# A change to a kernel

A Trainium2 kernel in raw Bass for eight cores. Each change is traced through the code before it is run; then its result is given, and at the end why.

## The inputs

From the reference program:

~~~python
D_MODEL = 4096
BATCH = 1
SEQ = 8192
DEPTH = 1
HEAD_DIM = 128
N_Q_HEADS = D_MODEL // HEAD_DIM
N_KV_HEADS = max(N_Q_HEADS // 4, 1)
GROUP = N_Q_HEADS // N_KV_HEADS
ATTN_WIDTH = N_Q_HEADS * HEAD_DIM
KV_WIDTH = N_KV_HEADS * HEAD_DIM
WINDOW = 128
BLOCK = 128
ROPE_THETA = 500000.0
ROT_DIM = HEAD_DIM // 4
CONV_WIDTH = D_MODEL
CONV_K = 3
RMS_EPS = 1e-6
Q_END = ATTN_WIDTH
K_END = Q_END + KV_WIDTH
V_END = K_END + KV_WIDTH
AG_END = V_END + ATTN_WIDTH
CB_END = AG_END + CONV_WIDTH
CC_END = CB_END + CONV_WIDTH
CX_END = CC_END + CONV_WIDTH
CG_END = CX_END + CONV_WIDTH
MA_END = CG_END + D_MODEL
MB_END = MA_END + D_MODEL
IN_COLS = MB_END
kernel_name = "hybrid_gated_swa_shortconv_encoder"
def setup_inputs(seed: int = 0) -> dict:
    key = jax.random.key(seed)
    ks = jax.random.split(key, 12)
    f32 = jnp.float32
    x = jax.random.normal(ks[0], (BATCH, SEQ, D_MODEL), f32)
    norm_pre = 1.0 + 0.05 * jax.random.normal(ks[1], (DEPTH, D_MODEL), f32)
    w_in = jax.random.normal(ks[2], (DEPTH, D_MODEL, IN_COLS), f32) * D_MODEL ** -0.5
    b_merge = 0.1 * jax.random.normal(ks[3], (DEPTH, 2 * D_MODEL), f32)
    attn_sink = 0.5 * jax.random.normal(ks[4], (DEPTH, N_Q_HEADS), f32)
    conv_w = jax.random.normal(ks[5], (DEPTH, CONV_K, CONV_WIDTH), f32) * CONV_K ** -0.5
    conv_b = 0.05 * jax.random.normal(ks[6], (DEPTH, CONV_WIDTH), f32)
    w_attn_out = jax.random.normal(ks[7], (DEPTH, ATTN_WIDTH, D_MODEL), f32) * ATTN_WIDTH ** -0.5
    w_conv_out = jax.random.normal(ks[8], (DEPTH, CONV_WIDTH, D_MODEL), f32) * CONV_WIDTH ** -0.5
    w_out = jax.random.normal(ks[9], (DEPTH, D_MODEL, D_MODEL), f32) * D_MODEL ** -0.5
    norm_post = 1.0 + 0.05 * jax.random.normal(ks[10], (DEPTH, D_MODEL), f32)
    return {"x": x, "norm_pre": norm_pre, "w_in": w_in, "b_merge": b_merge,
            "attn_sink": attn_sink, "conv_w": conv_w, "conv_b": conv_b,
            "w_attn_out": w_attn_out, "w_conv_out": w_conv_out, "w_out": w_out,
            "norm_post": norm_post}
~~~

## The kernel

This version passes the check below. Parts that the changes do not touch are left out, as marked.

~~~python
import numpy as np
import ml_dtypes
from contextlib import ExitStack
import concourse.bass as bass
import concourse.mybir as mybir
from concourse.bass_utils import run_bass_kernel_spmd
F32 = mybir.dt.float32
BF16 = mybir.dt.bfloat16
F16 = mybir.dt.float16
AF = mybir.ActivationFunctionType
ALU = mybir.AluOpType
AX = mybir.AxisListType
D = 4096
S = 8192
NCORES = 8
TOK = S // NCORES
EXT = TOK + 256
KC = D // 128
NQH = 32
NKVH = 8
EPS = 1e-6
SCALE = 128 ** -0.5
NSLOT = 4
NMB = 8
T_Q, T_K, T_V, T_AG, T_CB, T_CC, T_CX, T_CG, T_MA, T_MB = 0, 32, 40, 48, 80, 112, 144, 176, 208, 240
N_IN = 272
SCRATCH = 8192
SB_CONST = SCRATCH + 128
SB_RING = SB_CONST + 6784
SB_SU = SB_RING + NSLOT * 8192
SB_SLOT = SB_SU + 12288
COLS = 514
SLOT = 16 * COLS * 2
SB_X0 = SB_SLOT + 7 * SLOT
SB_X1 = SB_X0 + SLOT
SB_SN = SB_X1 + SLOT
SB_TL = SB_SN + 2 * 2080
SB_END = 229344
class Sig:
    def __init__(self, handle, events, step=1):
        self.h = handle
        self.step = step
        self.at = {k: step * (i + 1) for i, k in enumerate(events)}
        self.n = 0
    def on(self, event):
        self.n += self.step
        assert self.at[event] == self.n, event
        return self.h
def build_nc():
    nc = bass.Bass("TRN2", target_bir_lowering=False, dynamic_dma_scratch_size=SCRATCH)
    din = lambda name, shape, dt=F32: nc.dram_tensor(name, shape, dt, kind="ExternalInput").ap()
# ... lines 52 to 60 left out
    gpost_d = din("gpost", [128, D])
    gpre_d = din("gpre", [1, D])
    identb_d = din("identb", [128, 128], BF16)
    identh_d = din("identh", [128, 128], F16)
    masks_d = din("masks", [128, 3 * 772], BF16)
    cos_d = din("cosT", [48, EXT])
    sin_d = din("sinT", [48, EXT])
    out_d = nc.dram_tensor("out", [TOK, D], F32, kind="ExternalOutput").ap()
    dscr = lambda name, shape, dt: nc.dram_tensor(name, shape, dt, kind="Internal").ap()
    q_sp = dscr("q_sp", [NQH, 128, TOK], BF16)
    k_sp = dscr("k_sp", [NKVH, 128, EXT], BF16)
    v_sp = dscr("v_sp", [NKVH, 128, EXT], BF16)
    a_sp = dscr("a_sp", [KC, 128, TOK], F32)
    c_sp = dscr("c_sp", [KC, 128, TOK], F32)
    ag_sp = dscr("ag_sp", [2, 2, 128, 16, 512], F16)
    cb_sp = dscr("cb_sp", [2, 2, 128, 16, 512], BF16)
    ga_sp = dscr("ga_sp", [KC, 128, TOK], F32)
    gb_sp = dscr("gb_sp", [KC, 128, TOK], F32)
    ma_sp = dscr("ma_sp", [KC, 128, TOK], F32)
    m_sp = dscr("m_sp", [2, 128, 16, 512], BF16)
    wo_h = dscr("wo_h", [KC, 128, D], F16)
    with ExitStack() as es:
        at = lambda name, shape, dt, off: nc.alloc_sbuf_tensor_at(name, shape, dt, offset=off)
        sig = lambda name, events, step=1: Sig(es.enter_context(nc.semaphore(name)), list(events), step)
        dsig = lambda name, events: sig(name, events, 16)
        def region(base, end=SB_END):
            pos = [base]
            def take(name, shape, dt):
                n = 4 if dt == F32 else 2
                for s_ in shape[1:]:
                    n *= s_
                t = at(name, shape, dt, pos[0])
                pos[0] += (n + 31) // 32 * 32
                assert pos[0] <= end, name
                return t
            return take
        P = region(SB_CONST, SB_RING)
        bm = P("bm_s", [128, 64], F32)
        sinkb = P("sink_s", [128, NQH], F32)
        convw = P("convw_s", [128, 3 * KC], F32)
        convb = P("convb_s", [128, KC], F32)
        identb = P("identb_s", [128, 128], BF16)
        identh = P("identh_s", [128, 128], F16)
        sinks = P("sinks_s", [128, NQH], F32)
        masks = P("masks_s", [128, 3 * 772], BF16)
        ssq = P("ssq_s", [128, 64], F32)
        rso = P("rso_s", [128, 32], F32)
        st = P("st_s", [128, 48], F32)
        ring = [at("wr%d" % i, [128, D], F16, SB_RING + i * 8192) for i in range(NSLOT)]
        ps = es.enter_context(nc.psum_tensor("ps", [128, 4096], F32))
        banks = [ps[:, i * 512:(i + 1) * 512] for i in range(8)]
        bbf = [banks[i][:].bitcast(BF16) for i in range(8)]
        bhf = [banks[i][:].bitcast(F16) for i in range(8)]
        T1, T2, T4 = (at("t%d" % n, [128, 16, 128], F16, SB_SU + i * 4096) for i, n in enumerate((1, 2, 4)))
        snapA = at("snapA", [128, 513], F32, SB_SN)
        snapB = at("snapB", [128, 513], F32, SB_SN + 2080)
        where = {n: SB_SLOT + i * SLOT for i, n in enumerate(("Q11", "Q12", "Q21", "Q22", "G1", "G2", "G4", "X0", "X1"))}
        hq = lambda n: at("h" + n, [128, 16, COLS], F16, where[n])
        hs = {n: hq(n) for n in ("Q11", "Q12", "Q21", "Q22", "G1", "G2", "G4")}
        hM = [[hs["Q11"], hs["Q12"]], [hs["Q21"], hs["Q22"]]]
        SRC = [{"A11": hs["Q11"], "A12": hs["Q12"], "A22": hs["Q22"], "S1": hs["G1"], "S2": hs["G2"], "S3": hs["Q21"],
                "S4": hs["G4"], "A21": hs["Q21"]}]
        AT1 = {"A11": "Q11", "A12": "Q12", "A21": "X0", "A22": "X1", "S1": "G2", "S2": "G1", "S3": "X0", "S4": "Q21"}
        AT2 = {"A11": "Q11", "A12": "Q12", "A21": "G4", "A22": "Q22", "S1": "G1", "S2": "G2", "S3": "G4", "S4": "X0"}
        for tag, dt, places in (("a", F16, AT1), ("b", BF16, AT2)):
            made = {n: at(tag + n, [128, 16, 512], dt, where[n]) for n in sorted(set(places.values()))}
            SRC.append({r: made[n] for r, n in places.items()})
        MAT = [["Q21", "Q12"], ["X1", "Q11"]]
        mM = [[at("m" + n, [128, 16, 512], BF16, where[n]) for n in row] for row in MAT]
        xt = [at("xt%d" % i, [128, D], F32, where[n]) for i, n in enumerate(("G4", "G1", "G2"))]
        g1 = xt[2][0:1, :]
        hH = at("hH", [128, KC, 256], F16, SB_X0)
        junk = hH[:, :, 0:128]
        gbc = at("gbc", [128, D], F32, SB_X1)
        hnb = [at("hnb%d" % i, [128, D], F16, off) for i, off in enumerate((SB_SU, SB_TL))]
        sgst = [at("sgst%d" % i, [128, TOK], F32, off) for i, off in enumerate((SB_SU + 8192, SB_TL + 8192))]
        ones = at("ones", [1, 128], F32, SB_TL + 12288)
        qst = [at("qst%d" % i, [128, 512], BF16, SB_TL + i * 1024) for i in range(4)]
        hst = at("hst", [128, 512], BF16, SB_TL + 4096)
        P = region(SB_X1, SB_SN)
        cosT = P("cosT_s", [48, EXT], F32)
        sinT = P("sinT_s", [48, EXT], F32)
        rt = P("rt", [48, 512], F32)
        rsw = P("rsw", [48, 512], F32)
        u_s = at("u", [128, 1026], F32, SB_X0)
        c0t = at("c0t", [128, TOK], F32, SB_X0 + 4128)
        cc1 = at("cc1", [128, 513], F32, SB_X0 + 8224)
        c2t = [at("c2t%d" % i, [128, TOK], F32, SB_X1 + i * 4096) for i in range(2)]
        P = region(SB_X0, SB_X1)
        sM = [P("sM%d" % i, [128, 2, 385], F32) for i in range(2)]
        pT = [P("pT%d" % i, [128, 768], BF16) for i in range(2)]
        nm = P("nm", [128, 8], F32)
        den = P("den", [128, 8], F32)
        rden = P("rden", [128, 8], F32)
        qT = [at("qT%d" % i, [128, 4, 256], BF16, SB_X0 + 10304 + i * 2048) for i in range(2)]
        pb16 = [at("pb%d" % i, [128, 384], BF16, SB_X1 + i * 768) for i in range(6)]
        kT = [at("kT%d" % i, [128, EXT], BF16, SB_X1 + 8192 + i * 2560) for i in range(2)]
        vtok = [at("vtok%d" % i, [128, 10, 128], BF16, SB_X1 + off) for i, off in enumerate((13312, 4608))]
        s2 = ps[:, 4 * 512:6 * 512].rearrange("p (b n) -> p b n", n=512)
        tile4 = lambda name: [at("%s%d" % (name, i), [128, 512], F32, SB_TL + i * 2048) for i in range(4)]
        cl, go, al, gl, gb = (tile4(n) for n in ("cl", "go", "al", "gl", "gb"))
        cbo = [at("cbo%d" % i, [128, 512], BF16, SB_TL + 8192 + i * 1024) for i in range(2)]
        ago = [at("ago%d" % i, [128, 2, 256], F32, SB_TL + 10240 + i * 2048) for i in range(2)]
        agq = [at("agq%d" % i, [128, 512], F16, SB_TL + 8192 + i * 1024) for i in range(4)]
        ma = [at("ma%d" % i, [128, 512], F32, SB_TL + 8192 + i * 2048) for i in range(3)]
        mo = [at("mo%d" % i, [128, 512], BF16, SB_TL + 14336 + i * 1024) for i in range(2)]
        oA = [at("oA%d" % i, [128, D], F32, where[n]) for i, n in enumerate(("G4", "Q22", "G1", "G2", "X1", "Q11"))]
        gpc = [at("gpc%d" % i, [128, 512], F32, SB_CONST + 1536 + i * 2048) for i in range(2)]
        ojunk = at("ojunk", [128, 256], BF16, SB_CONST + 1536 + 4096)
        ojunk2 = at("ojunk2", [128, 512], BF16, SB_SU + 10240)
        sq = at("sq", [128, 8, 16], F32, SB_TL + 16384)
        half_of = lambda n, base: at(n, [128, 16, 256], BF16, base)
        oS = {"S1": half_of("oS1", where["X0"]), "S2": half_of("oS2", where["X0"] + 8192),
              "S3": half_of("oS3", SB_TL), "S4": half_of("oS4", SB_TL + 8192)}
        x6, x7 = at("x6", [128, D], F32, SB_TL), at("x7", [128, D], F32, where["X0"])
        tb = at("tb", [128, 16, 256], F16, SB_SU)
        snap5 = at("snap5", [128, 512], F32, SB_SU + 8192)
        def o_operand(h, r):
            if r[0] == "S":
                return oS[r][:]
            u, k = int(r[1]) - 1, int(r[2]) - 1
            return mM[h][k][:, :, u * 256:u * 256 + 256]
        TROW = lambda tt: (tt + 4) % 8 * 128
        o_piece = lambda tt, a, n: oA[tt % 6][:, a:a + n]
        PT, KIND = [], []
        for kind, other, js in (("V", "V", range(0, NKVH, 2)), ("K", "K", range(0, NKVH, 2)), ("Q", "Q", range(0, NQH, 2)),
                                ("CC", "CX", range(KC)), ("CB", "CG", range(KC)), ("MA", "MA", range(0, KC, 2)),
                                ("AG", "AG", range(0, KC, 2)), ("MB", "MB", range(NMB, KC, 2)),
                                ("WA", "WA", range(0, KC, 2)), ("WB", "WB", range(0, KC, 2))):
            for j in js:
                PT.append(((kind, j), (other, j + 1 if kind == other else j)))
                KIND.append(kind)
        NPAIR = len(PT)
        FIRST = {kind: KIND.index(kind) for kind in KIND}
        P_K, P_Q, P_CC, P_CB, P_MA = (FIRST[k] for k in ("K", "Q", "CC", "CB", "MA"))
        P_AG, P_MB, P_WA, P_WB = (FIRST[k] for k in ("AG", "MB", "WA", "WB"))
        PHASE = lambda p: 0 if p < P_WA else 1 if p < P_WB else 2
        of = lambda *kinds: [p for p in range(NPAIR) if KIND[p] in kinds]
        GATES = of("MA", "MB")
        W = [("MB", j) for j in range(NMB)] + [name for pair in PT for name in pair]
        n_pool = len(W)
        W += [("WO", k, q) for k in range(16) for q in range(4)]
        place = {name: n for n, name in enumerate(W)}
        tile_of = {"AG": T_AG, "K": T_K, "V": T_V, "Q": T_Q, "MB": T_MB, "MA": T_MA, "CC": T_CC, "CX": T_CX,
                   "CB": T_CB, "CG": T_CG}
        def weights_of(name):
            kind, j = name
            return w_a[j] if kind == "WA" else w_b[j] if kind == "WB" else w_in[tile_of[kind] + j]
        MULS = "1265734"
        CLOSE = (P_WA - 1, P_WB - 1, NPAIR - 1)
        O_BLOCKS = [1, 2, 3, 4, 5, 6, 7, 12, 13, 14]
        CLASSIC = [k for k in range(16) if k not in O_BLOCKS]
        def o_products(k):
            first = [] if k - 1 in O_BLOCKS else [(("o", k), "1")]
            after = [(("o", k + 1), "1")] if k + 1 in O_BLOCKS else []
            return first + [(("o", k), m) for m in "25637"] + after + [(("o", k), "4")]
        def products(p):
            seq = [] if p in CLOSE else [(p, "1"), (p, "2")]
            if p + 1 in CLOSE:
                seq += [(p + 1, "1"), (p + 1, "2")]
            return seq + [(p, m) for m in MULS[2:]]
        ROLE = {"1": "A11", "2": "A12", "6": "S2", "5": "S1", "7": "S3", "3": "S4", "4": "A22"}
        HF = [(0, 0), (1, 1), (0, 1), (1, 0)]
        HALVES = [slice(0, 512), slice(512, 1024)]
        def acc(p, which):
            if KIND[p] == "CC":
                base = {"a": (1024, 0)[p % 2], "b": 2048, "c": 3072}[which]
                return ps[:, base + 256:base + 769]
            return banks[{"a": (3, 0)[p % 2], "b": 5 if p in CLOSE else 1, "c": 2}[which]]
        def quarter_of(p, i):
            return (acc(p, "b"), snapA[:, 0:512], acc(p, "c"), acc(p, "a"))[i]
        NU = 16 * NKVH
        NSL = NU + 4
        slots_in = lambda p: [3 * (p - P_CB) + i if 0 <= 3 * (p - P_CB) + i < NSL else None for i in range(3)]
        ORDER = list(range(1, 9)) + [9, 0]
        PARTS = [{1: 4, 2: 4, 9: 1, 0: 1}.get(t, 2) for t in ORDER]
        GBANK = lambda h, c: h if c < 2 else (4, 5, 0, 1)[h]
        EBANK = lambda n, g: 4 + g if n < 6 else 6 + g % 2
        GPAIR = [None] * 4 + [(6, 7), (0, 1), (2, 3), (4, 5)]
        SNAPS_O = []
        for k in O_BLOCKS:
            SNAPS_O += [] if k - 1 in O_BLOCKS else [(("o", k), "1")]
            SNAPS_O += [(("o", k), "5"), (("o", k), "6")] + ([(("o", k + 1), "1")] if k + 1 in O_BLOCKS else [])
        EVICT = []
        for k in range(16):
            EVICT += [(k, i, u) for i in (0, 2, 1, 3) for u in range(2)] if k in O_BLOCKS else [(k, t) for t in range(4)]
        o_last = lambda k: (k, 3, 1) if k in O_BLOCKS else (k, 3)
        o_before = lambda k: O_BLOCKS[O_BLOCKS.index(k) - 1]
        S_FIRST = [k for k in O_BLOCKS if k in (1, 12)]
        o_bank = lambda k, which: banks[4 * ((k + 1) % 2) + "abc".index(which)]
        O_HALF = lambda k: 1 - k // 8
        ld_ident = dsig("ld_ident", [0])
        ld_bm = dsig("ld_bm", [0])
        ld_gpre = dsig("ld_gpre", [0])
        ld_x = [[dsig("ld_x%d_%d" % (b, p), [n for n in range(b, 10, 3) if p < PARTS[n]]) for p in range(PARTS[b])]
                for b in range(3)]
        ld_w = [dsig("ld_w%d" % i, [n for n in range(n_pool) if n % NSLOT == i]) for i in range(NSLOT)]
        ld_wh = [dsig("ld_wh%d" % i, [0]) for i in range(NSLOT)]
        ld_wo = [dsig("ld_wo%d" % i, [n for n in range(n_pool, len(W)) if n % NSLOT == i]) for i in range(NSLOT)]
        ld_const = dsig("ld_const", range(5))
        ld_tabs = dsig("ld_tabs", range(2))
        ld_gpost = [dsig("ld_gpost%d" % i, range(i, 16, 2)) for i in range(2)]
        spill = [dsig("spill%d" % i, range(i, NMB, 2)) for i in range(2)]
        st_h = dsig("st_h", [(p, f) for p in range(P_Q) for f in range(2)])
        ld_k = [dsig("ld_k%d" % i, range(i, NKVH, 2)) for i in range(2)]
        ld_v = [dsig("ld_v%d" % i, range(i, NKVH, 2)) for i in range(2)]
        ld_qt = [dsig("ld_qt%d" % i, range(i, NU // 4, 2)) for i in range(2)]
        st_a = [dsig("st_a%d" % i, range(NU // 4)) for i in range(2)]
        st_c = [dsig("st_c%d" % i, range(i, KC, 2)) for i in range(2)]
        st_cb = [dsig("st_cb%d" % i, range(P_CB, P_MA)) for i in range(2)]
        ld_t = [dsig("ld_t%d" % i, list(range(P_CB + i // 2, P_MA, 2)) + of("AG", "WA", "WB")) for i in range(4)]
        st_t = [dsig("st_t%d" % i, list(range(P_CC)) + list(range(P_MA, P_WB))) for i in range(4)]
        NQB = 4 * (NPAIR - P_WB)
        ld_ma = [dsig("ld_ma%d" % i, range(i, NQB, 3)) for i in range(3)]
        st_m = [dsig("st_m%d" % i, range(NQB // 2 + i, NQB - 8, 2)) for i in range(2)]
        ld_q = {r: dsig("ld_" + r, [(f, k) for f in (1, 2) for k in range(1 if r[1] == "1" else 4)]) for r in ("A11", "A12", "A21", "A22")}
        ready_q = lambda f, r: ld_q[r].at[f, 0 if r[1] == "1" else 3]
        ld_m = [dsig("ld_m%d" % h, [0]) for h in range(2)]
        wo_cast = dsig("wo_cast", range(KC))
        gb_mm = sig("gb_mm", range(4))
        turned = sig("turned", [(n, g) for n in range(10) for g in range(4)])
        half_done = sig("half_done", range(4))
        done = sig("tile_done", [n for n, name in enumerate(W) if n < NMB or name[0] == "WO" and name[1] in CLASSIC[:-1] and name[2] < 3])
        prod = sig("prod", [x for p in range(NPAIR) for x in products(p)] + [x for k in O_BLOCKS for x in o_products(k)])
        halo_mm = sig("halo_mm", range(P_Q))
        s_done = sig("s_done", range(NU))
        t_done = sig("t_done", range(NU))
        v_done = sig("v_done", range(NU))
        o_mm = sig("o_mm", [(k, t) for k in CLASSIC for t in range(4)])
        squared = sig("squared", [(n, p) for n in range(10) for p in range(PARTS[n])])
        rooted = sig("rooted", range(10))
        hT_act = sig("hT_act", [(n, g) for n in range(10) for g in (0, 2)])
        gB_act = sig("gB_act", [(0, 0), (1, 0), (0, 1), (1, 1), (2, 0), (2, 1), (3, 0), (3, 1)]
                     + [(j, 1) for j in range(4, NMB)])
        snap = sig("snap", [(p, m) for p in range(NPAIR) for m in "165"] + SNAPS_O)
        ev = [sig("ev%d" % i, of("V", "K", "Q", "MA", "MB")) for i in range(4)]
        halo_ev = sig("halo_ev", range(P_Q))
        silu = [sig("silu%d" % i, of("CB", "AG") if i in (1, 2) else of("AG")) for i in range(4)]
        p_exp = sig("p_exp", range(NU))
        p_norm = sig("p_norm", range(NU))
        pT_ev = sig("pT_ev", range(NU))
        c_mid = sig("c_mid", range(KC))
        o_sq = sig("o_sq", EVICT)
        o_root = sig("o_root", range(8))
        ones_set = sig("ones_set", [0])
        gbc_set = sig("gbc_set", range(4))
        sq_sum = sig("sq_sum", range(8))
        mean_sq = sig("mean_sq", range(10))
        inv_rms = sig("inv_rms", range(10))
        normed = sig("normed", [(n, p) for n in range(10) for p in range(PARTS[n])])
        hT_dve = sig("hT_dve", [(n, g) for n in range(10) for g in (1, 3)])
        sink_set = sig("sink_set", [-1] + list(range(NKVH)))
        rsw_set = sig("rsw_set", [0])
        comb = sig("comb", [(f, r) for f in range(3) for r in (("S1", "S2", "S4", "S3") if f == 0 else
                                                               ("S1", "S2", "S3", "S4"))]
                   + [("o", h, r) for h in (1, 0)[:len(S_FIRST)] for r in ("S1", "S2", "S4", "S3")])
        halo_comb = sig("halo_comb", [0, 1, 2, 3, "S1", "S2", "S4", "S3"])
        t12 = sig("t12", [(p, n) for p in range(NPAIR) for n in (1, 2)] + [(("o", k), n) for k in O_BLOCKS for n in (1, 2)])
        t3 = sig("t3", list(range(NPAIR)) + [("o", k) for k in O_BLOCKS])
        t4 = sig("t4", list(range(NPAIR)) + [("o", k) for k in O_BLOCKS])
        csum = sig("csum", [(p, i) for p in range(NPAIR) for i in range(3)] + [(("o", k), i) for k in O_BLOCKS for i in (0, 2, 1)])
        fin = [sig("fin%d" % i, of("K", "Q", "CB", "AG", "WA", "WB")) for i in range(4)]
        ROT = []
        for p in range(P_K, P_CC):
            ROT += [(p - 1, 3)] if p > P_K else []
            ROT += [(p, "h0"), (p, "h1")] if p < P_Q else []
            ROT += [(p, 0), (p, 1), (p, 2)]
        ROT.append((P_CC - 1, 3))
        halo_rd = sig("halo_rd", [(p, f) for p in range(P_K, P_Q) for f in range(2)])
        rot_half = sig("rot_half", [(r, i) for r in ROT for i in range(2)])
        rot_done = sig("rot_done", ROT)
        u_set = sig("u_set", [(p, h) for p in of("CC") for h in range(2)])
        c_1 = sig("c_1", range(KC))
        c_2 = sig("c_2", range(KC))
        masked = sig("masked", range(NU))
        maxed = sig("maxed", range(NU))
        recip = sig("recip", range(NU))
        a_out = sig("a_out", range(NU))
        m_out = sig("m_out", range(NQB))
        o_sum = sig("o_sum", range(8))
        o_mean = sig("o_mean", range(8))
        o_inv = sig("o_inv", range(8))
        o_scaled = sig("o_scaled", EVICT)
        sq_zero = sig("sq_zero", [0])
        xbuf = {}
        FIRST_HALF = [(tt, p) for p in range(4) for tt in (0, 1)] + [(tt, p) for tt in (2, 3) for p in range(4)]
        for n, (tt, p) in enumerate(FIRST_HALF):
            a = 2048 + n % 2 * 1024
            xbuf[tt, p] = (oA[4 + n % 4 // 2][:, a:a + 1024], n % 4)
        for p in range(4):
            for tt, t, n in ((4, oA[2], 6), (5, oA[3], 7), (6, x6, 8), (7, x7, 9)):
                xbuf[tt, p] = (t[:, p * 1024:(p + 1) * 1024], n)
        PIECES = lambda tt: [(p, a, 512 if tt == 7 and p == 3 else 1024)
                             for p in range(4) for a in range(p * 1024, (p + 1) * 1024, 512 if tt == 7 and p == 3 else 1024)]
        ld_xr = [dsig("ld_xr%d" % b, FIRST_HALF[b::4] if b < 4 else range(4) if b < 8 else [0]) for b in (0, 1, 2, 3, 6, 7, 8, 9)]
        x_ready = lambda tt, p: (ld_xr[xbuf[tt, p][1]], (tt, p)) if tt < 4 else (ld_xr[tt], 3 if tt < 6 else 0)
        o_fin = sig("o_fin", [(tt, p * 1024) for tt, p in FIRST_HALF] + [(tt, a) for tt in range(4, 8) for p, a, n in PIECES(tt)])
        st_o = [[dsig("st_o%d_%d" % (tt, p), [a for q, a, n in PIECES(tt) if q == p]) for p in range(4)]
                for tt in range(2)]
        st_r = [dsig("st_r%d" % tt, [a for p, a, n in PIECES(tt)] if tt < 7 else
                     sorted([a for p, a, n in PIECES(7)], key=lambda a: a // 1024 % 2 == 0)) for tt in range(2, 8)]
        def used(p, i):
            kind = KIND[p]
            if kind in ("V", "MA", "MB"):
                return ev[i], p
            if kind == "CC":
                return (csum, (p, 0)) if i == 0 else (u_set, (p, 0 if i == 2 else 1))
            return fin[i], p
        def wait_used(e, p, i):
            sem, event = used(p, i)
            e.wait_ge(sem.h, sem.at[event])
# ... lines 372 to 442 left out
        def unit_at(s, back):
            return s - back if 0 <= s - back < NU else None
# ... lines 445 to 598 left out
            def turn_both():
                yield from pe_turn(e, 6)
                yield from pe_turn(e, 7)
# ... lines 602 to 630 left out
                def steps(t, i):
                    n = place["WO", k, i]
                    wt = ring[n % NSLOT][:].rearrange("p (k n) -> p k n", n=256)
                    for kt in range(16):
                        yield e.matmul(banks[base + t][:, i // 2 * 256:i // 2 * 256 + 256],
                                       mM[half][i % 2][:, kt, t * 128:t * 128 + 128], wt[:, kt, :],
                                       start=(i == 0 and kt == 0), stop=(i % 2 == 1 and kt == 15), skip_group_check=True)
# ... lines 638 to 740 left out
        def turned_out(n, g):
            b, t = EBANK(n, g), ORDER[n]
            ks = slice(g * 8, (g + 1) * 8)
            if t in (0, 9):
                dst = hH[:, ks, 0:128] if t == 0 else hH[:, ks, 128:256]
            else:
                dst = hM[(t - 1) // 4][g // 2][:, g % 2 * 8:g % 2 * 8 + 8, (t - 1) % 4 * 128:(t - 1) % 4 * 128 + 128]
            return dst, bhf[b][:, :].rearrange("p (k d) -> p k d", d=128)
        def act_turned(e, n):
            for g in (0, 2):
                dst, src = turned_out(n, g)
                e.wait_ge(turned.h, turned.at[n, g])
                if n == 9 and g == 0:
                    e.wait_ge(squared.h, squared.at[9, 0])
                e.activation(dst, src, AF.Copy).then_inc(hT_act.on((n, g)), 1)
# ... lines 756 to 813 left out
        def wait_quarter(e, p, i):
            if i == 3:
                e.wait_ge(prod.h, prod.at[p, "4"])
            else:
                e.wait_ge(csum.h, csum.at[p, i])
        def act_stage(e, p, i):
            wait_quarter(e, p, i)
            if p:
                e.wait_ge(st_t[i].h, st_t[i].at[p - 1])
            elif i == 0:
                e.wait_ge(turned.h, turned.at[9, 3])
            e.activation(qst[i][:], quarter_of(p, i), AF.Copy).then_inc(ev[i].on(p), 1)
        def act_halo(e, p):
            e.wait_ge(halo_mm.h, halo_mm.at[p])
            if p:
                e.wait_ge(st_h.h, st_h.at[p - 1, 1])
            e.activation(hst[:], banks[4 + p % 2], AF.Copy).then_inc(halo_ev.on(p), 1)
# ... lines 831 to 843 left out
        def act_silu(e, p, i):
            wait_quarter(e, p, i)
            x = quarter_of(p, i)
            e.activation(x, x, AF.Silu).then_inc(silu[i].on(p), 1)
        def act_conv_mid(e, c):
            e.wait_ge(u_set.h, u_set.at[P_CC + c, 0])
            e.wait_ge(u_set.h, u_set.at[P_CC + c, 1])
            if c:
                e.wait_ge(c_2.h, c_2.at[c - 1])
            else:
                e.wait_ge(halo_comb.h, halo_comb.at["S3"])
            e.activation(c0t[:], u_s[:, 1:1025], AF.Identity, bias=convb[:, c:c + 1],
                         scale=convw[:, KC + c:KC + c + 1]).then_inc(c_mid.on(c), 1)
# ... lines 857 to 887 left out
        def scalar(e):
# ... lines 889 to 917 left out
            def root(tt):
                e.wait_ge(o_mean.h, o_mean.at[tt])
                e.activation(rso[:, 16 + tt:17 + tt], rso[:, 8 + tt:9 + tt], AF.Sqrt).then_inc(o_root.on(tt), 1)
            def square(k, t, src, event, cols):
                tt, c = O_HALF(k) * -4 + 4 + t, k % 8
                if event != EVICT[0]:
                    e.wait_ge(o_sq.h, o_sq.at[EVICT[EVICT.index(event) - 1]])
                else:
                    e.wait_ge(sq_zero.h, 1)
                junk2 = ojunk2 if cols == slice(0, 2) else ojunk
                e.activation(junk2[:], src, AF.Square, accum_out=sq[:, tt, 2 * c + cols.start:2 * c + cols.start + 1]).then_inc(
                    o_sq.on(event), 1)
            def classic(k):
                base = 4 * ((k + 1) % 2)
                for t in range(4):
                    e.wait_ge(o_mm.h, o_mm.at[k, t])
                    square(k, t, banks[base + t][:], (k, t), slice(0, 2))
                    if k == 15:
                        root(4 + t)
            def squares(k, i):
                h, f = HF[i]
                ok = ("o", k)
                if i == 3:
                    e.wait_ge(prod.h, prod.at[ok, "4"])
                else:
                    e.wait_ge(csum.h, csum.at[ok, i])
                src = (o_bank(k, "b"), snap5[:], o_bank(k, "c"), o_bank(k, "a"))[i]
                for u in range(2):
                    square(k, 2 * h + u, src[:, u * 256:u * 256 + 256], (k, i, u), slice(f, f + 1))
# ... lines 947 to 963 left out
            for k in range(16):
# ... lines 965 to 969 left out
                else:
# ... lines 971 to 976 left out
                    squares(k, 1)
                    if k + 1 in O_BLOCKS:
                        o_snapshot(k + 1, "1")
                    squares(k, 3)
            for p, a, n in PIECES(7):
                if p % 2:
                    e.wait_ge(o_fin.h, o_fin.at[7, a])
                    e.dma_start(out=out_d[TROW(7):TROW(7) + 128, a:a + n], in_=o_piece(7, a, n)).then_inc(st_r[5].on(a), 16)
        def dve_normed(e, n):
# ... lines 986 to 1005 left out
        def dve_turned(e, n):
            for g in (1, 3):
                dst, src = turned_out(n, g)
                e.wait_ge(turned.h, turned.at[n, g])
                if n == 9 and g == 1:
                    e.wait_ge(squared.h, squared.at[9, 0])
                e.tensor_copy(dst, src).then_inc(hT_dve.on((n, g)), 1)
# ... lines 1013 to 1052 left out
        def pair_weights(p):
            n1, n2 = NMB + 2 * p, NMB + 2 * p + 1
            return n1, n2, ring[n1 % NSLOT], ring[n2 % NSLOT]
# ... lines 1056 to 1067 left out
        def dve_t3(e, p):
            n1, n2, w1, w2 = pair_weights(p)
            if p < P_Q:
                e.wait_ge(halo_mm.h, halo_mm.at[p])
            e.tensor_tensor(w2[:, 0:2048], w2[:, 2048:4096], w2[:, 0:2048], ALU.subtract).then_inc(t3.on(p), 1)
        def dve_t4(e, p):
            n1, n2, w1, w2 = pair_weights(p)
            if p:
                e.wait_ge(prod.h, prod.at[p - 1, "4"])
            else:
                e.wait_ge(spill[0].h, spill[0].at[NMB - 2])
            e.wait_ge(t12.h, t12.at[p, 2])
            e.tensor_tensor(flat(T4), w1[:, 2048:4096], flat(T2), ALU.subtract).then_inc(t4.on(p), 1)
# ... lines 1081 to 1091 left out
        def dve_c22(e, p):
            n = 513 if KIND[p] == "CC" else 512
            e.wait_ge(prod.h, prod.at[p, "7"])
            e.wait_ge(snap.h, snap.at[p, "5"])
            e.tensor_tensor(snapA[:, 0:n], snapA[:, 0:n], acc(p, "a"), ALU.add).then_inc(csum.on((p, 1)), 1)
        def dve_c12(e, p):
            n, c = 513 if KIND[p] == "CC" else 512, acc(p, "c")
            e.wait_ge(prod.h, prod.at[p, "3"])
            e.wait_ge(snap.h, snap.at[p, "6"])
            e.tensor_tensor(c, snapB[:, 0:n], c, ALU.add).then_inc(csum.on((p, 2)), 1)
# ... lines 1102 to 1142 left out
        def dve_sinks(e, g):
            e.tensor_copy(s2[:, :, 385:386], sinks[:, 4 * g:4 * g + 2].rearrange("p (a b) -> p a b", b=1))
            e.tensor_copy(s2[:, :, 0:1], sinks[:, 4 * g + 2:4 * g + 4].rearrange("p (a b) -> p a b", b=1)).then_inc(
                sink_set.on(g), 1)
# ... lines 1147 to 1191 left out
        def dve_gate_a(e, p, i):
            e.wait_ge(silu[i].h, silu[i].at[p])
            e.wait_ge(ld_t[i].h, ld_t[i].at[p])
            if p > P_AG:
                e.wait_ge(st_t[i].h, st_t[i].at[p - 1])
            else:
                for hp in range(2):
                    e.wait_ge(st_a[hp].h, st_a[hp].at[NU // 4 - 1])
                    e.wait_ge(st_cb[hp].h, st_cb[hp].at[P_MA - 1])
            e.tensor_tensor(agq[i][:], al[i][:], quarter_of(p, i), ALU.mult).then_inc(fin[i].on(p), 1)
        def dve_merge_a(e, p, i):
            e.wait_ge(ld_t[i].h, ld_t[i].at[p])
            wait_quarter(e, p, i)
            e.tensor_tensor(gl[i][:], gl[i][:], quarter_of(p, i), ALU.mult).then_inc(fin[i].on(p), 1)
# ... lines 1206 to 1222 left out
        def dve_quarter(e, p, i):
            kind = KIND[p]
            if kind in ("K", "Q"):
                dve_rotate(e, (p, i))
            elif kind == "CB":
                dve_gate_c(e, p, i)
            elif kind == "AG":
                dve_gate_a(e, p, i)
            elif kind == "WA":
                dve_merge_a(e, p, i)
            elif kind == "WB":
                dve_merge_b(e, p, i)
# ... lines 1235 to 1257 left out
            if opens:
                dve_comb(e, PHASE(p), "S4")
            if p < P_Q:
                dve_t3(e, p)
            if kind == "K":
                dve_rotate(e, (p, "h0"))
                dve_rotate(e, (p, "h1"))
            merges = kind in ("WA", "WB")
            if not merges:
                dve_quarter(e, p, 0)
            for s in slots[:2]:
                if s is not None:
                    dve_slot(e, s)
            if p == P_Q:
                dve_edge_columns(e)
            if closes:
                dve_comb(e, PHASE(closes), "S1")
            if p + 1 < NPAIR:
                dve_t12(e, p + 1)
                if p + 1 >= P_Q:
                    dve_t3(e, p + 1)
            dve_c22(e, p)
            if kind not in ("CB", "AG") and not merges:
                dve_quarter(e, p, 1)
            if closes:
                dve_comb(e, PHASE(closes), "S2")
            dve_c12(e, p)
            if slots[2] is not None:
                dve_slot(e, slots[2])
            if kind == "CC":
                dve_u(e, p, 0)
                dve_u(e, p, 1)
            elif kind == "AG":
                for i in (1, 2, 3):
                    dve_quarter(e, p, i)
            elif kind == "CB":
                for i in (2, 3, 1):
                    dve_quarter(e, p, i)
            elif merges:
                for i in range(4):
                    dve_quarter(e, p, i)
            else:
                dve_quarter(e, p, 2)
                if kind not in ("K", "Q"):
                    dve_quarter(e, p, 3)
            if closes:
                dve_comb(e, PHASE(closes), "S3")
        def vector(e):
            e.memset(ones[:], 1.0).then_inc(ones_set.on(0), 1)
            for p in range(4):
                e.wait_ge(gb_mm.h, gb_mm.at[p])
                e.tensor_copy(gbc[:, p * 1024:(p + 1) * 1024], ps[:, p * 1024:(p + 1) * 1024]).then_inc(gbc_set.on(p), 1)
            for n in (0, 2, 4, 6):
                dve_normed(e, n)
                dve_normed(e, n + 1)
                dve_turned(e, n)
                dve_turned(e, n + 1)
            dve_normed(e, 8)
            dve_normed(e, 9)
            dve_comb(e, 0, "S1")
            dve_turned(e, 8)
            dve_turned(e, 9)
            dve_comb(e, 0, "S2")
            dve_comb(e, 0, "S4")
            dve_t12(e, 0)
            dve_comb(e, 0, "S3")
            e.wait_ge(ld_const.h, ld_const.at[4])
            e.tensor_scalar(sinks[:], sinkb[:], 1.0 / SCALE, None, ALU.mult).then_inc(sink_set.on(-1), 1)
            e.wait_ge(normed.h, normed.at[9, 0])
            e.memset(rsw[0:32, :], 0.0).then_inc(rsw_set.on(0), 1)
            for p in range(NPAIR):
                dve_pair(e, p)
            def mean(tt, event):
                e.wait_ge(o_sq.h, o_sq.at[event])
                e.reduce_sum(rso[:, tt:tt + 1], sq[:, tt, :], AX.X).then_inc(o_sum.on(tt), 1)
                e.wait_ge(o_sum.h, o_sum.at[tt])
                e.tensor_scalar(rso[:, 8 + tt:9 + tt], rso[:, tt:tt + 1], 1.0 / D, EPS, ALU.mult, ALU.add).then_inc(
                    o_mean.on(tt), 1)
            def finish(tt, event, pieces):
                if pieces[0][1] == 0:
                    e.wait_ge(o_root.h, o_root.at[tt])
                    e.reciprocal(rso[:, 24 + tt:25 + tt], rso[:, 16 + tt:17 + tt]).then_inc(o_inv.on(tt), 1)
                    e.wait_ge(o_inv.h, o_inv.at[tt])
                    e.wait_ge(o_scaled.h, o_scaled.at[event])
                for p, a, n in pieces:
                    buf = xbuf[tt, p][0]
                    sem, loaded = x_ready(tt, p)
                    e.wait_ge(sem.h, sem.at[loaded])
                    e.scalar_tensor_tensor(o_piece(tt, a, n), o_piece(tt, a, n), rso[:, 24 + tt:25 + tt],
                                           buf[:, a - p * 1024:a - p * 1024 + n], ALU.mult, ALU.add).then_inc(
                                               o_fin.on((tt, a)), 1)
            def o_sums(h, roles):
                A = lambda r: o_operand(h, r)
                for r in roles:
                    if h:
                        e.wait_ge(prod.h, prod.at[NPAIR - 1, "4"])
                        e.wait_ge(ld_m[h].h, 16)
                        e.wait_ge(m_out.h, m_out.at[NQB - 1])
                    else:
                        e.wait_ge(prod.h, prod.at[("o", 7), {"S1": "5", "S2": "6", "S4": "3", "S3": "7"}[r]])
                        e.wait_ge(ld_m[h].h, 16)
                    if r != "S1":
                        e.wait_ge(comb.h, comb.at["o", h, {"S2": "S1", "S4": "S2", "S3": "S4"}[r]])
                    a, b, op = {"S1": ("A21", "A22", ALU.add), "S2": ("S1", "A11", ALU.subtract),
                                "S4": ("A12", "S2", ALU.subtract), "S3": ("A11", "A21", ALU.subtract)}[r]
                    e.tensor_tensor(A(r), A(a), A(b), op).then_inc(comb.on(("o", h, r)), 1)
            wo = lambda k, i: ring[place["WO", k, i] % NSLOT][:].rearrange("p (k n) -> p k n", n=256)
            def wo_wait(k, i):
                n = place["WO", k, i]
                e.wait_ge(ld_wo[n % NSLOT].h, ld_wo[n % NSLOT].at[n])
            def o_t1(k):
                wo_wait(k, 0)
                wo_wait(k, 2)
                e.wait_ge(prod.h, prod.at[("o", k), "1"])
                e.tensor_tensor(wo(k, 0), wo(k, 2), wo(k, 0), ALU.subtract).then_inc(t12.on((("o", k), 1)), 1)
            def o_t2(k):
                wo_wait(k, 3)
                e.wait_ge(prod.h, prod.at[("o", o_before(k)), "4"] if k > 1 else prod.at[NPAIR - 1, "4"])
                e.wait_ge(t12.h, t12.at[("o", k), 1])
                e.tensor_tensor(tb[:], wo(k, 3), wo(k, 0), ALU.subtract).then_inc(t12.on((("o", k), 2)), 1)
            def o_t3(k):
                e.tensor_tensor(wo(k, 2), wo(k, 3), wo(k, 2), ALU.subtract).then_inc(t3.on(("o", k)), 1)
            def o_t4(k):
                wo_wait(k, 1)
                e.wait_ge(prod.h, prod.at[("o", k), "6"])
                e.tensor_tensor(tb[:], wo(k, 1), tb[:], ALU.subtract).then_inc(t4.on(("o", k)), 1)
            def o_sum_c(k, i):
                ok = ("o", k)
                if i == 0:
                    b = o_bank(k, "b")
                    e.wait_ge(prod.h, prod.at[ok, "2"])
                    e.wait_ge(snap.h, snap.at[ok, "1"])
                    e.tensor_tensor(b, snapA[:, 0:512], b, ALU.add).then_inc(csum.on((ok, 0)), 1)
                elif i == 2:
                    c = o_bank(k, "c")
                    e.wait_ge(prod.h, prod.at[ok, "3"])
                    e.wait_ge(snap.h, snap.at[ok, "6"])
                    e.tensor_tensor(c, snapB[:, 0:512], c, ALU.add).then_inc(csum.on((ok, 2)), 1)
                else:
                    e.wait_ge(prod.h, prod.at[ok, "7"])
                    e.wait_ge(snap.h, snap.at[ok, "5"])
                    e.tensor_tensor(snap5[:], snap5[:], o_bank(k, "a"), ALU.add).then_inc(csum.on((ok, 1)), 1)
            def scaled(k, tt, src, event, a, n):
                c = k % 8
                e.wait_ge(o_sq.h, o_sq.at[event if len(event) == 2 else (k, event[1], 1)])
                e.wait_ge(ld_gpost[k % 2].h, ld_gpost[k % 2].at[k])
                if tt >= 6 and c % 2 == 0:
                    e.wait_ge(st_o[tt - 6][c // 2].h, 16)
                if k == 8:
                    e.wait_ge(prod.h, prod.at[("o", 7), "4"])
                e.tensor_tensor(o_piece(tt, c * 512 + a, n), src, gpc[k % 2][:, a:a + n], ALU.mult).then_inc(
                    o_scaled.on(event), 1)
            def evict(k, i):
                h, f = HF[i]
                src = (o_bank(k, "b"), snap5[:], o_bank(k, "c"), o_bank(k, "a"))[i]
                for u in range(2):
                    scaled(k, 4 - 4 * O_HALF(k) + 2 * h + u, src[:, u * 256:u * 256 + 256], (k, i, u), f * 256, 256)
            def finish_first_half(k):
                for tt, p in FIRST_HALF[4 * (k - 8):4 * (k - 7)]:
                    finish(tt, o_last(7), PIECES(tt)[p:p + 1])
            e.memset(sq[:], 0.0).then_inc(sq_zero.on(0), 1)
            o_sums(1, ("S1", "S2", "S4", "S3"))
            for k in range(15):
                if k in O_BLOCKS and k - 1 in CLASSIC:
                    o_t1(k)
                if k in O_BLOCKS:
                    o_t2(k)
                if k - 1 in O_BLOCKS:
                    evict(k - 1, 3)
                if k == 8:
                    for tt in range(4):
                        mean(tt, o_last(7))
                if k in CLASSIC:
                    if k >= 8:
                        finish_first_half(k)
                    if k == 11 and len(S_FIRST) == 2:
                        o_sums(0, ("S1", "S2", "S4", "S3"))
                    for t in range(4):
                        scaled(k, 4 - 4 * O_HALF(k) + t, banks[4 * ((k + 1) % 2) + t][:], (k, t), 0, 512)
                else:
                    o_sum_c(k, 0)
                    o_t3(k)
                    evict(k, 0)
                    o_t4(k)
                    o_sum_c(k, 2)
                    evict(k, 2)
                    o_sum_c(k, 1)
                    evict(k, 1)
                    if k + 1 in O_BLOCKS:
                        o_t1(k + 1)
            if 14 in O_BLOCKS:
                evict(14, 3)
            for t in range(4):
                mean(4 + t, (15, t))
                scaled(15, 4 + t, banks[t][:], (15, t), 0, 512)
                finish(4 + t, (15, t), PIECES(4 + t))
        def gpsimd(e):
            def load(n):
                if n >= NSLOT:
                    wait_ring(e, n)
                e.dma_start(out=ring[n % NSLOT][:], in_=weights_of(W[n])).then_inc(ld_w[n % NSLOT].on(n), 16)
            def load_halves(n):
                src = weights_of(W[n])
                e.dma_start(out=ring[n][:, 0:2048], in_=src[:, 0:2048]).then_inc(ld_wh[n].on(0), 16)
                e.dma_start(out=ring[n][:, 2048:4096], in_=src[:, 2048:4096]).then_inc(ld_w[n].on(n), 16)
            e.wait_ge(ld_x[1][2].h, ld_x[1][2].at[1])
            load_halves(0)
            e.wait_ge(ld_x[0][0].h, ld_x[0][0].at[3])
            load(1)
            load_halves(2)
            e.wait_ge(ld_x[2][0].h, ld_x[2][0].at[5])
            load_halves(3)
            for n in range(4, n_pool):
                load(n)
                p = (n - NMB) // 2
                if n % 2 and P_Q <= p < P_Q + KC:
                    c = p - P_Q
                    e.dma_start(out=wo_h[c], in_=w_o[c]).then_inc(wo_cast.on(c), 16)
            def load_x(tt, p):
                buf, b = xbuf[tt, p]
                r = TROW(tt) + 128
                e.dma_start(out=buf, in_=x_ext[r:r + 128, p * 1024:(p + 1) * 1024]).then_inc(ld_xr[b].on((tt, p)), 16)
            def load_row(tt, out):
                r = TROW(tt) + 128
                e.dma_start(out=out[:], in_=x_ext[r:r + 128, :]).then_inc(ld_xr[tt].on(0), 16)
            e.wait_ge(prod.h, prod.at[("o", 7), "4"])
            for tt, p in FIRST_HALF[0:4]:
                load_x(tt, p)
            for n, (tt, p) in enumerate(FIRST_HALF):
                a = p * 1024
                e.wait_ge(o_fin.h, o_fin.at[tt, a])
                e.dma_start(out=out_d[TROW(tt):TROW(tt) + 128, a:a + 1024], in_=o_piece(tt, a, 1024)).then_inc(
                    (st_o[tt][p] if tt < 2 else st_r[tt - 2]).on(a), 16)
                if n + 4 < len(FIRST_HALF):
                    load_x(*FIRST_HALF[n + 4])
            for tt in (4, 5):
                e.wait_ge(st_r[tt - 4].h, 64)
                r = TROW(tt) + 128
                for p in range(4):
                    if p % 2 == 0:
                        e.wait_ge(o_scaled.h, o_scaled.at[o_last(2 * tt + 2 + p // 2)])
                    e.dma_start(out=xbuf[tt, p][0], in_=x_ext[r:r + 128, p * 1024:(p + 1) * 1024]).then_inc(ld_xr[tt].on(p), 16)
            e.wait_ge(prod.h, prod.at[("o", O_BLOCKS[-1]), "4"])
            for n in range(len(W) - 4, len(W)):
                e.wait_ge(ld_wo[n % NSLOT].h, ld_wo[n % NSLOT].at[n])
            load_row(6, x6)
            load_row(7, x7)
        def sync(e):
            def load_xt(n):
                t, k = ORDER[n], PARTS[n]
                w = D // k
                if n >= 3:
                    e.wait_ge(normed.h, normed.at[n - 3, PARTS[n - 3] - 1])
                for p in range(k):
                    e.dma_start(out=xt[n % 3][:, p * w:(p + 1) * w],
                                in_=x_ext[t * 128:(t + 1) * 128, p * w:(p + 1) * w]).then_inc(ld_x[n % 3][p].on(n), 16)
            def spill_gate(j):
                e.wait_ge(gB_act.h, gB_act.at[j, 1])
                e.dma_start(out=gb_sp[j], in_=sgst[j % 2][:]).then_inc(spill[j % 2].on(j), 16)
            e.dma_start(out=identh[:], in_=identh_d).then_inc(ld_ident.on(0), 16)
            e.dma_start(out=g1, in_=gpre_d).then_inc(ld_gpre.on(0), 16)
            load_xt(0)
            load_xt(1)
            e.wait_ge(gb_mm.h, gb_mm.at[3])
            e.wait_ge(ld_wh[0].h, 16)
            load_xt(2)
            load_xt(3)
            e.wait_ge(ld_wh[2].h, 16)
            e.dma_start(out=bm[:], in_=bm_d).then_inc(ld_bm.on(0), 16)
            load_xt(4)
            load_xt(5)
            e.wait_ge(ld_wh[3].h, 16)
            load_xt(6)
            load_xt(7)
            load_xt(8)
            load_xt(9)
            for i, (t, d) in enumerate([(sinkb, sink_d), (convw, convw_d), (convb, convb_d), (masks, masks_d),
                                        (identb, identb_d)]):
                e.dma_start(out=t[:], in_=d).then_inc(ld_const.on(i), 16)
            for j in range(NMB):
                spill_gate(j)
            e.wait_ge(normed.h, normed.at[9, 0])
            e.dma_start(out=cosT[:], in_=cos_d).then_inc(ld_tabs.on(0), 16)
            e.dma_start(out=sinT[:], in_=sin_d).then_inc(ld_tabs.on(1), 16)
            blocks = lambda t: t.rearrange("p (b n) -> p b n", n=128)
            edges = lambda t: blocks(t)[:, 0::9, :]
            def store_head(p, i):
                (kind, j), (h, f) = PT[p][0], HF[i]
                if kind == "V":
                    e.wait_ge(ev[i].h, ev[i].at[p])
                else:
                    e.wait_ge(rot_done.h, rot_done.at[p, i])
                if kind == "Q":
                    out = q_sp[j + f][:, 512 * h:512 * h + 512]
                else:
                    out = (v_sp if kind == "V" else k_sp)[j + f][:, 128 + 512 * h:640 + 512 * h]
                e.dma_start(out=out, in_=qst[i][:]).then_inc(st_t[i].on(p), 16)
            for p in range(P_CC):
                store_head(p, 0)
                if p < P_Q:
                    kind, j = PT[p][0]
# ... lines 1559 to 1567 left out
            def load_kv(g, v=True, k=True):
                if k:
                    if g >= 2:
                        e.wait_ge(s_done.h, s_done.at[16 * (g - 2) + 15])
                    e.dma_start(out=kT[g % 2][:], in_=k_sp[g]).then_inc(ld_k[g % 2].on(g), 16)
                if v:
                    if g >= 2:
                        e.wait_ge(v_done.h, v_done.at[16 * (g - 2) + 15])
                    e.dma_start(out=vtok[g % 2][:].rearrange("p b n -> p (b n)"), in_=v_sp[g]).then_inc(ld_v[g % 2].on(g), 16)
            def load_qt(n):
                if n >= 2:
                    e.wait_ge(s_done.h, s_done.at[4 * (n - 2) + 3])
                g, b = n // 4, n % 4
                e.dma_start(out=qT[n % 2][:], in_=q_sp[4 * g:4 * g + 4, :, 256 * b:256 * b + 256].rearrange("h p t -> p h t")
                            ).then_inc(ld_qt[n % 2].on(n), 16)
            def load_c(p):
                for h in range(2):
                    n = 2 * ((p - P_CB) % 2) + h
                    e.dma_start(out=cl[n][:], in_=c_sp[p - P_CB][:, HALVES[h]]).then_inc(ld_t[n].on(p), 16)
# ... lines 1587 to 1605 left out
            def store_c(p):
                for h in range(2):
                    wait_used(e, p, 1 if h else 2)
                    k, j = divmod(p - P_CB, 16)
                    e.dma_start(out=cb_sp[h, k][:, j, :], in_=cbo[h][:]).then_inc(st_cb[h].on(p), 16)
                if p + 2 < P_MA:
                    load_c(p + 2)
            def store_gates(p):
                sp = ga_sp if KIND[p] == "MA" else gb_sp
                for i, (h, f) in enumerate(HF):
                    e.wait_ge(ev[i].h, ev[i].at[p])
                    e.dma_start(out=sp[PT[p][f][1]][:, HALVES[h]], in_=go[i][:]).then_inc(st_t[i].on(p), 16)
# ... lines 1618 to 1640 left out
            def load_a(p, i):
                h, f = HF[i]
                e.dma_start(out=al[i][:], in_=a_sp[PT[p][f][1]][:, HALVES[h]]).then_inc(ld_t[i].on(p), 16)
# ... lines 1644 to 1655 left out
            def load_operand(f, r, part=None):
                h, k = int(r[1]) - 1, int(r[2]) - 1
                sp = ag_sp if f == 1 else cb_sp
                if part is None:
                    e.dma_start(out=SRC[f][r][:], in_=sp[h, k]).then_inc(ld_q[r].on((f, 0)), 16)
                else:
                    js = slice(4 * part, 4 * part + 4)
                    e.dma_start(out=SRC[f][r][:, js, :], in_=sp[h, k][:, js, :]).then_inc(ld_q[r].on((f, part)), 16)
# ... lines 1664 to 1677 left out
            def load_ga(p, i):
                h, f = HF[i]
                e.dma_start(out=gl[i][:], in_=ga_sp[PT[p][f][1]][:, HALVES[h]]).then_inc(ld_t[i].on(p), 16)
# ... lines 1681 to 1704 left out
            def load_gb(q):
                p, (h, f) = P_WB + q // 4, HF[q % 4]
                e.dma_start(out=gb[q % 4][:], in_=gb_sp[PT[p][f][1]][:, HALVES[h]]).then_inc(ld_t[q % 4].on(p), 16)
            def load_ma(q):
                p, (h, f) = P_WB + q // 4, HF[q % 4]
                e.dma_start(out=ma[q % 3][:], in_=ma_sp[PT[p][f][1]][:, HALVES[h]]).then_inc(ld_ma[q % 3].on(q), 16)
            def load_gpost(k):
                e.dma_start(out=gpc[k % 2][:], in_=gpost_d[:, k % 8 * 512:k % 8 * 512 + 512]).then_inc(ld_gpost[k % 2].on(k), 16)
            def load_wo(n):
                wait_ring(e, n)
                _, k, q = W[n]
                e.dma_start(out=ring[n % NSLOT][:], in_=wo_h[k % 8 * 4 + q]).then_inc(ld_wo[n % NSLOT].on(n), 16)
# ... lines 1717 to 1749 left out
            for tt in range(4, 8):
                for p, a, n in PIECES(tt):
                    if tt < 7 or p % 2 == 0:
                        e.wait_ge(o_fin.h, o_fin.at[tt, a])
                        e.dma_start(out=out_d[TROW(tt):TROW(tt) + 128, a:a + n], in_=o_piece(tt, a, n)).then_inc(
                            st_r[tt - 2].on(a), 16)
# ... lines 1756 to 1764 left out
def _tiles(w, n):
    r, c = w.shape
    return np.ascontiguousarray(w.reshape(r // 128, 128, c // n, n).transpose(2, 1, 0, 3)).reshape(c // n, 128, r // 128 * n)
def _host_prep(x, norm_pre, w_in, b_merge, attn_sink, conv_w, conv_b, w_attn_out, w_conv_out, w_out, norm_post):
# ... lines 1769 to 1790 left out
    NEG = np.float32(-1e30)
# ... lines 1792 to 1818 left out
def kernel(x, norm_pre, w_in, b_merge, attn_sink, conv_w, conv_b, w_attn_out, w_conv_out, w_out, norm_post):
    in_maps = _host_prep(x, norm_pre, w_in, b_merge, attn_sink, conv_w, conv_b, w_attn_out, w_conv_out, w_out,
                         norm_post)
    nc = build_nc()
    res = run_bass_kernel_spmd(nc, in_maps, core_ids=list(range(NCORES)))
    outs = [np.asarray(r["out"], dtype=np.float32) for r in res.results]
    return np.concatenate(outs, axis=0).reshape(1, S, D)
~~~

## The check

Each version is built for the chip and then run in the instruction-level simulator with its race detector on. The run must end, and the outputs must be finite and agree with the reference within bounds. A version can fail by a data race, a semaphore race, a deadlock, NaN or inf, wrong values, a read of memory that it has not written, or a refusal by the build. The simulator fills memory that was never written with NaN and refuses most reads of bytes that still belong to an earlier tile.

## Change 1, to the kernel above

~~~diff
--- before.py
+++ after.py
@@ -208,7 +208,7 @@
             return w_a[j] if kind == "WA" else w_b[j] if kind == "WB" else w_in[tile_of[kind] + j]
         MULS = "1265734"
         CLOSE = (P_WA - 1, P_WB - 1, NPAIR - 1)
-        O_BLOCKS = [1, 2, 3, 4, 5, 6, 7, 12, 13, 14]
+        O_BLOCKS = [1, 2, 3, 4, 5, 6, 7]
         CLASSIC = [k for k in range(16) if k not in O_BLOCKS]
         def o_products(k):
             first = [] if k - 1 in O_BLOCKS else [(("o", k), "1")]
@@ -1405,6 +1405,8 @@
                     e.wait_ge(st_o[tt - 6][c // 2].h, 16)
                 if k == 8:
                     e.wait_ge(prod.h, prod.at[("o", 7), "4"])
+                elif k == 12:
+                    e.wait_ge(o_fin.h, o_fin.at[3, 3072])
                 e.tensor_tensor(o_piece(tt, c * 512 + a, n), src, gpc[k % 2][:, a:a + n], ALU.mult).then_inc(
                     o_scaled.on(event), 1)
             def evict(k, i):
~~~

### Trace

1. Hunk 1 shortens `O_BLOCKS` to `[1..7]`. `CLASSIC` becomes 0 and 8..15, `S_FIRST` becomes `[1]`, and the event lists of `prod`, `snap`, `t12`, `t3`, `t4`, `csum`, `comb`, `done`, `o_mm`, `EVICT` (`o_sq`, `o_scaled`) all follow. Hunk 2 adds, in `scaled`, a wait on `o_fin.at[3, 3072]` when `k == 12`, on the vector queue.

2. Are the event lists still met in order? Blocks 12 to 14 now give `(k, t)` for t 0..3 in `EVICT`. The vector loop at k=12 takes `if k in CLASSIC` and calls `scaled(..., (k, t), 0, 512)` in that order. Block 15 follows after the loop. `evict(7, 3)` still runs at the top of k=8, ahead of `(8, 0)`. `if 14 in O_BLOCKS` now skips, and no `(14, 3, u)` event remains. The order matches.

3. `comb` lists `h in (1, 0)[:1]`, so h=1 only. `o_sums(0, ...)` is guarded by `len(S_FIRST) == 2` and is not issued. Both sides agree.

4. `finish_first_half(k)` is now also called at k=12, 13, 14. The slice for k=12 is `FIRST_HALF[16:20]`, empty for 16 entries; 13 and 14 are empty too. No repeated finish occurs.

5. Could the added wait hang? `o_fin` lists the 16 `FIRST_HALF` events first, and the last is `(3, 3072)`, value 16. Vector issues it inside `finish_first_half(11)`, before block 12. Its data comes from `load_x` of entry 15, which gpsimd issues after entry 11 finishes at k=10 and is stored from the queue. No instruction behind the wait is needed, so it is met.

6. What does it protect? At k=12, c=4, so tt=4 and 5 write columns 2048 on of `oA[4]` and `oA[5]`, the x buffers of the first half (`a = 2048 + n % 2 * 1024`). The wait makes the last reading `scalar_tensor_tensor` complete first. Columns below 2048, written for k=8..11, do not overlap those buffers.

7. Rows tt=6 and 7 go to `oA[0]` and `oA[1]`. At k=12, `st_o[tt - 6][2]` is awaited; entries (0,2) and (1,2) finish at k=9. At k=14, `st_o[..][3]` belongs to the same trip, k=9. Both are reachable.

8. The gpsimd tail now waits for `prod.at[("o", 7), "4"]` rather than block 14's. Does `x6` at `SB_TL` or `x7` at X0 overwrite live operands? Those bytes hold `oS` S1..S4, now made only for h=1 and read by blocks 1 to 7. Product `"4"` is the last in `o_products(7)`, and the Trainium skill's tensor page says matmuls complete in program order. Classic blocks 8..15 read `mM[0]`, in Q21 and Q12, which are elsewhere. `sq` begins at `SB_TL + 16384`, exactly where `x6` ends; `x7` takes 16384 of the slot's 16448 bytes.

9. The loads for tt=4, 5 wait on `o_last(10)` to `o_last(13)`. For 12 and 13 this is now `(12, 3)` and `(13, 3)`, both present in `EVICT`. Vector reaches them without needing those x rows, because `finish(4...)` comes after block 15. No cycle forms.

10. PSUM: classic blocks use base 4*((k+1)%2): 11 has 0, 12 has 4, 13 has 0, 14 has 4, 15 has 0. This is the alternation of 8 to 11. Reuse after two blocks needs waits in `o_classic`, which are left out. Parts of `tensor`, `wait_ring` and the sync load order are left out too.

11. Removed vector waits: `o_sums(0)` awaited `ld_m[0]`, but classic block 8 reads `mM[0]` before that point, so it was not the first guard. The removed t1..t4 also waited on `ld_wo`; classic blocks read `ring` on the tensor queue, with their guards in left-out lines.

12. Values: classic `square` uses `slice(0, 2)`, so it accumulates into column 2c; column 2c+1 stays at the `memset(sq[:], 0.0)` value. `reduce_sum` over 16 columns remains right. The layout `wo_h[k % 8 * 4 + q]` and the matmul in `steps` hold for any k, and direct products are no less accurate than the combined ones. `ojunk2` ends at SB_SU+11264, inside its 12288.

13. No fault follows from the printed lines. The riskiest new access is the earlier-gated `load_row(6, x6)` over S3 and S4, closed by the wait on `prod.at[("o", 7), "4"]`; the write at k=12 into the x buffers is closed by the new `o_fin` wait. The forecast is a pass, with residual doubt from the left-out queue code.

Verdict before the run: it passes the check (chance of passing: 87 in 100).

### Result

The version passed the check.

## Why change 1 passed

A near version failed with a data race:

~~~text
RaceCondition: Single-core race (core 0)
WRITE(oA4_168) without proper synchronization with prior op READ(oA4_168) which is DVE instruction #2824, but this WRITE is only synchronized with DVE instructions through #2823.
Prior Instruction I-45347 : DVE TensorScalarPtr out=[dt.float32@oA3_167_set:[[4096, 128], [1, 1024]]] in=[dt.float32@oA3_167_set:[[4096, 128], [1, 1024]], dt.float32@rso_s_52_set+27:[[32, 128], [1, 1]], dt.float32@oA4_168_set+2048:[[4096, 128], [1, 1024]]] op0=AluOpType.mult reverse0=False op1=AluOpType.add reverse1=False apply_transpose=False is_tensor_scalar_addr=False is_scalar_tensor_tensor=True is_tensor_tensor_scan=False negate_second_output=False  update:S[o_fin]++1
[cut]
~~~

From that version to this one:

~~~diff
--- before.py
+++ after.py
@@ -1406,4 +1406,6 @@
                 if k == 8:
                     e.wait_ge(prod.h, prod.at[("o", 7), "4"])
+                elif k == 12:
+                    e.wait_ge(o_fin.h, o_fin.at[3, 3072])
                 e.tensor_tensor(o_piece(tt, c * 512 + a, n), src, gpc[k % 2][:, a:a + n], ALU.mult).then_inc(
                     o_scaled.on(event), 1)
~~~

The weakest place was the x buffers of the first half. `FIRST_HALF` entries 12 to 15, the pieces of tt=3, finish at k=11. Entries 12 and 13 read `oA[4]` from columns 2048 and 3072, and entries 14 and 15 read `oA[5]` likewise. At k=12, c is 4, so `scaled` writes tt=4 and 5 from column 2048 of the same tensors.

The added `e.wait_ge(o_fin.h, o_fin.at[3, 3072])` waits for count 16, the last of those reads, and cannot hang: vector issues that finish before block 12.

The near version differs only by this wait. Its message names the pair: a READ of `oA4_168` at `+2048` by a `TensorScalarPtr` writing columns 0 to 1023 of `oA3`, which is the finish of (3, 0), against a later WRITE synchronized only through DVE #2823, one short of #2824. The rule comes from the message: the detector does not let DVE issue order alone order this write after this read.

In the kernel before the change, `o_sums(0, ...)` stood between at k=11. Its later roles wait on `comb` increments from vector instructions issued after those finishes, which likely covered them. The old block 12 held more of the kind: `o_t2(12)` waits on `t12` from `o_t1(12)`, and `evict(12, 0)` waits on `o_sq`, which the scalar queue raises only after `csum` from `o_sum_c(12, 0)`. All of these vector instructions are issued after those finishes. With block 12 classic and `S_FIRST` down to one entry, the `comb` and `t12` waits and the `csum` wait in front of `o_sq` are gone. The simulator pass settles nothing about the chip.

The trace in hindsight. Step 6 decided it, and its numbers recount: columns from 2048, and `o_fin` at 16 as in step 5. No step that carries the verdict is false; step 11 is loose in giving `ld_wo` waits to all of t1..t4, since the printed `o_t3` holds no wait. Step 11 is incomplete: for the removed `o_sums(0)` it names only `ld_m[0]`, though that block also waited on `prod` and, for three of its four roles, on `comb`; it also leaves out the `t12` wait of the removed `o_t2(12)` and the `csum` to `o_sq` chain in front of the removed `evict(12, 0)`. These and the `comb` waits were the likely old ordering of the x buffers. Steps 10 and 11 rested on left-out lines for PSUM reuse, the ring and the guard of `mM[0]`. The pass settles those doubts for the simulator only. Step 13 ranked `load_row(6, x6)` above the place where the near version failed, but named the `o_fin` wait as well.

To carry over. When blocks are turned from one form to another, list every semaphore wait that goes with the removed code, and check whether a later write on the same engine into a reused buffer relied on one of them to order it after an earlier read.
